# A change to a kernel

A Trainium2 kernel in Tile. Each change is traced through the code before it is run; then its result is given, and at the end why.

## The inputs

From the reference program:

~~~python
D_MODEL = 1024
BATCH = 1
SEQ = 256
DEPTH = 2
N_A = DEPTH // 2
N_B = DEPTH - N_A
D_FF = ((8 * D_MODEL // 3 + 127) // 128) * 128
FFN_RES_SCALE = 0.5
D_A = 2 * D_MODEL
CHUNK = 128
SGU_GROUPS = 8
SGU_GROUP_DIM = D_A // SGU_GROUPS
SB_HEADS = 16
SB_HEAD_DIM = D_MODEL // SB_HEADS
SB_KV_HEADS = 4
SB_GROUP = SB_HEADS // SB_KV_HEADS
Q_BLOCK = 128
NORM_EPS = 1e-6
LN_EPS = 1e-5
kernel_name = "yoco_gmlp_stickbreak_macaron"
_drawn_inputs = setup_inputs
def setup_inputs(seed: int = 0) -> dict:
    key = jax.random.key(seed)
    ks = jax.random.split(key, 20)
    f32 = jnp.float32
    nrm = lambda k, shape, fan_in: jax.random.normal(k, shape, f32) * (fan_in ** -0.5)
    gain = lambda k, shape: 1.0 + 0.02 * jax.random.normal(k, shape, f32)
    HD = SB_HEADS * SB_HEAD_DIM
    KVD = SB_KV_HEADS * SB_HEAD_DIM
    return {
        "x": jax.random.normal(ks[0], (BATCH, SEQ, D_MODEL), f32),
        "ffn_norm": gain(ks[1], (DEPTH, 2, D_MODEL)),
        "ffn_w_in": nrm(ks[2], (DEPTH, 2, D_MODEL, 2 * D_FF), D_MODEL),
        "ffn_w_out": nrm(ks[3], (DEPTH, 2, D_FF, D_MODEL), D_FF),
        "mix_norm": gain(ks[4], (DEPTH, D_MODEL)),
        "a_w_in": nrm(ks[5], (N_A, D_MODEL, 2 * D_A), D_MODEL),
        "a_ln_g": gain(ks[6], (N_A, D_A)),
        "a_ln_b": 0.02 * jax.random.normal(ks[7], (N_A, D_A), f32),
        "a_w_s": 0.5 * nrm(ks[8], (N_A, SGU_GROUPS, CHUNK, CHUNK), CHUNK),
        "a_b_s": gain(ks[9], (N_A, SGU_GROUPS, CHUNK)),
        "a_w_out": nrm(ks[10], (N_A, D_A, D_MODEL), D_A),
        "kv_norm": gain(ks[11], (D_MODEL,)),
        "w_kv": nrm(ks[12], (D_MODEL, 2 * KVD), D_MODEL),
        "b_w_q": nrm(ks[13], (N_B, D_MODEL, HD), D_MODEL),
        "b_w_o": nrm(ks[14], (N_B, HD, D_MODEL), HD),
        "final_norm": gain(ks[15], (D_MODEL,)),
    }
def setup_inputs(seed=0):
    import zlib
    import numpy as np
    out = dict(_drawn_inputs(seed))
    spreads = {}
    factors = {'ffn_norm': 3.791,
     'mix_norm': 4.031,
     'a_ln_g': 33.464,
     'a_ln_b': 32.377,
     'a_b_s': 5.034,
     'kv_norm': 21.57,
     'final_norm': 8.105}
    for name, (base, spread) in spreads.items():
        noise = np.random.default_rng([zlib.crc32(name.encode()), seed]).standard_normal(out[name].shape)
        drawn = base * np.exp(spread * noise) if base else spread * noise
        out[name] = __import__('jax').numpy.asarray(drawn.astype(out[name].dtype))
    for name, factor in factors.items():
        out[name] = (out[name] * factor).astype(out[name].dtype)
    return out
~~~

## The kernel

This version passes the check below.

~~~python
from contextlib import ExitStack
import concourse.bass as bass
import concourse.tile as tile
from concourse import mybir
from concourse.masks import make_identity
from concourse._compat import with_exitstack
F32 = mybir.dt.float32
F32R = mybir.dt.float32r
I32 = mybir.dt.int32
AF = mybir.ActivationFunctionType
ALU = mybir.AluOpType
PSUM = bass.MemoryType.PSUM
P = 128
T = 256
D = 1024
KC = D // P
DFF = 2816
NPAIR = DFF // 256
DA = 2048
UNIT = 1024
RMS_EPS = 1e-6
LN_EPS = 1e-5
RAW_AHEAD = 7
SPLIT_AHEAD = 5
WARM = 6, 10
ATT_STEPS = (
    "z0 p0 q2 z1 t0 z2 p1 v0 p2 t1 z3 v1 t2 q3 p3 z4 p4 y o0 z5 v2 "
    "t3 o1 p5 z6 v3 p6 t4 o2 z7 v4 t5 o3 p7 v5 t6 o4 v6 t7 o5 v7 o6 o7"
)
class Weights:
    def __init__(self, tc, raw_pool, hi_pool, lo_pool):
        self.nc = tc.nc
        self.keep_order = tc.keep_in_program_order
        self.strict = False
        self.behind = 0
        self.piece = UNIT
        self.pools = raw_pool, hi_pool, lo_pool
        self.sources = []
        self.raw = {}
        self.parts = {}
        self.loaded = 0
        self.split = 0
    def add(self, source):
        self.sources.append(source)
        return len(self.sources) - 1
    def order(self, ins):
        return self.keep_order(ins) if self.strict else ins
    def run_to(self, load, split):
        nc = self.nc
        while self.loaded < min(load, len(self.sources)):
            i = self.loaded
            raw = self.pools[0].tile([P, UNIT], F32, tag="raw", name=f"raw{i}")
            src = self.sources[i]
            view = raw if len(src.shape) == 2 else raw.rearrange("p (k c) -> p k c", k=src.shape[1])
            nc.sync.dma_start(view, src)
            self.raw[i] = raw
            self.loaded += 1
        while self.split < min(split, len(self.sources)):
            i = self.split
            raw = self.raw.pop(i)
            hi = self.pools[1].tile([P, UNIT], F32R, tag="whi", name=f"whi{i}")
            lo = self.pools[2].tile([P, UNIT], F32R, tag="wlo", name=f"wlo{i}")
            for c in range(0, UNIT, self.piece):
                cc = slice(c, c + self.piece)
                ins = nc.scalar.copy(hi[:, cc], raw[:, cc])
                self.order(ins)
                ins = nc.vector.tensor_sub(lo[:, cc], raw[:, cc], hi[:, cc].bitcast(F32))
                self.order(ins)
                if self.behind:
                    self.keep_order(ins)
                    self.behind -= 1
            self.parts[i] = hi, lo
            self.split += 1
    def get(self, i, inner):
        self.run_to(i + 1 + RAW_AHEAD, i + 1 + min(SPLIT_AHEAD, 2 + i // 2))
        hi, lo = self.parts.pop(i)
        if inner == UNIT:
            return hi, lo
        return tuple(t.rearrange("p (k c) -> p k c", c=inner) for t in (hi, lo))
@with_exitstack
def trunk(
    ctx: ExitStack,
    tc: tile.TileContext,
    x,
    ffn_norm,
    ffn_w_in,
    ffn_w_out,
    mix_norm,
    a_w_in,
    a_ln_g,
    a_ln_b,
    a_w_s,
    a_b_s,
    a_w_out,
    kv_norm,
    w_kv,
    b_w_q,
    b_w_o,
    final_norm,
    out,
):
    nc = tc.nc
    x = x[0]
    out = out[0]
    const = ctx.enter_context(tc.tile_pool(name="const", bufs=1))
    act = ctx.enter_context(tc.tile_pool(name="act", bufs=1))
    rawp = ctx.enter_context(tc.tile_pool(name="rawp", bufs=7))
    hip = ctx.enter_context(tc.tile_pool(name="hip", bufs=9))
    lop = ctx.enter_context(tc.tile_pool(name="lop", bufs=9))
    hp = ctx.enter_context(tc.tile_pool(name="hp", bufs=4))
    scr = ctx.enter_context(tc.tile_pool(name="scr", bufs=8))
    small = ctx.enter_context(tc.tile_pool(name="small", bufs=3))
    pg = ctx.enter_context(tc.tile_pool(name="pg", bufs=4, space=PSUM))
    py = ctx.enter_context(tc.tile_pool(name="py", bufs=4, space=PSUM))
    def gbank(name):
        return pg.tile([P, 512], F32, tag="pg", name=name)
    def ybank(name):
        return py.tile([P, 512], F32, tag="py", name=name)
    def scratch(name, width=512):
        return scr.tile([P, width], F32, tag="scr", name=name, padded_shape=[P, 516])
    def mm3(o, a, b, first, last):
        (ah, al), (bh, bl) = a, b
        nc.tensor.matmul(o, al, bh, start=first, stop=False, skip_group_check=True)
        nc.tensor.matmul(o, ah, bl, start=False, stop=False, skip_group_check=True)
        nc.tensor.matmul(o, ah, bh, start=False, stop=last, skip_group_check=True)
    def split(o_hi, o_lo, src):
        nc.scalar.copy(o_hi, src)
        nc.vector.tensor_sub(o_lo, src, o_hi.bitcast(F32))
    U_STEPS = [("in", 0), ("in", 1)]
    for j in range(2, 8):
        U_STEPS += [("in", j), ("mix", j - 2)]
        if j >= 3:
            U_STEPS += [("out", j - 3)]
    U_STEPS += [("mix", 6), ("out", 5), ("mix", 7), ("out", 6), ("out", 7)]
    W = Weights(tc, rawp, hip, lop)
    def cols(w, c0, kh):
        return w[kh * 512 : (kh + 1) * 512, c0 : c0 + 256].rearrange("(k p) c -> p k c", p=P)
    def rows(w, r0):
        return w[r0 : r0 + P, :]
    def plan_in_out(n, ins, w_out):
        steps = {}
        for j in range(n + 1):
            if j < n:
                steps["in", j] = [[W.add(cols(w, c0 + 256 * j, kh)) for w, c0 in ins] for kh in range(2)]
            if j:
                steps["out", j - 1] = [W.add(rows(w_out, 256 * (j - 1) + P * m)) for m in range(2)]
        return steps
    def plan_ffn(i, s):
        return plan_in_out(NPAIR, [(ffn_w_in[i, s], 0), (ffn_w_in[i, s], DFF)], ffn_w_out[i, s])
    plan00 = plan_ffn(0, 0)
    plan_v = [[W.add(cols(a_w_in[0], DA + 256 * j, kh)) for kh in range(2)] for j in range(8)]
    plan_u = {}
    for step in U_STEPS:
        kind, j = step
        if kind == "in":
            plan_u[step] = [W.add(cols(a_w_in[0], 256 * j, kh)) for kh in range(2)]
        elif kind == "out":
            plan_u[step] = [W.add(rows(a_w_out[0], 256 * j + P * m)) for m in range(2)]
    plan01 = plan_ffn(0, 1)
    plan_kv = [[W.add(cols(w_kv, 256 * j, kh)) for kh in range(2)] for j in range(2)]
    plan10 = plan_ffn(1, 0)
    plan_q = [[W.add(cols(b_w_q[0], 256 * j, kh)) for kh in range(2)] for j in range(4)]
    plan_o = [W.add(rows(b_w_o[0], P * b)) for b in range(8)]
    plan11 = plan_ffn(1, 1)
    xin = {}
    for hf in range(2):
        for tt in range(2):
            xin[tt, hf] = scratch(f"xin{tt}{hf}")
            nc.sync.dma_start(xin[tt, hf], x[tt * P : (tt + 1) * P, hf * 512 : (hf + 1) * 512])
        W.run_to(2 + 2 * hf, 0)
    ROWS = [[("ffn", ffn_norm.rearrange("a b (c p) -> (a b c) p", p=P))]]
    ROWS.append(
        [
            ("mix", mix_norm.rearrange("a (c p) -> (a c) p", p=P)),
            ("kv", kv_norm.rearrange("(c p) -> c p", p=P)),
            ("lng", a_ln_g.rearrange("a (c p) -> (a c) p", p=P)),
            ("lnb", a_ln_b.rearrange("a (c p) -> (a c) p", p=P)),
        ]
    )
    gT = [const.tile([P, sum(a.shape[0] for _, a in r)], F32, name=f"gT{i}") for i, r in enumerate(ROWS)]
    rowsb = [const.tile([t.shape[1], P], F32, name=f"rows{i}") for i, t in enumerate(gT)]
    gain_at = {}
    for i, group in enumerate(ROWS):
        r0 = 0
        for name, ap in group:
            n = ap.shape[0]
            gain_at[name] = gT[i], r0
            r0 += n
    def load_gains(i):
        for name, ap in ROWS[i]:
            r0 = gain_at[name][1]
            nc.scalar.dma_start(rowsb[i][r0 : r0 + ap.shape[0], :], ap)
    load_gains(0)
    ident = const.tile([P, P], F32, name="ident")
    make_identity(nc, ident)
    ones = const.tile([P, P], F32, name="ones")
    nc.vector.memset(ones, 1.0)
    table = const.tile([P, 1], F32, name="table")
    nc.scalar.activation(table, ones[:, :1], AF.Silu)
    def warm_up(n):
        bank = gbank("warm")
        for _ in range(n):
            W.order(nc.tensor.matmul(bank[:, :P], ones, ones, start=True, stop=True))
    def transpose_gains(i):
        n = gT[i].shape[1]
        pgain = gbank(f"pgain{i}")
        nc.tensor.transpose(pgain[:, :n], rowsb[i], ident[:n, :n])
        nc.vector.tensor_copy(gT[i], pgain[:, :n])
    def gain(name, i):
        t, c = gain_at[name]
        return t[:, c + i : c + i + 1]
    xT = act.tile([P, KC, T], F32, name="xT")
    xnh = act.tile([P, KC, T], F32R, name="xnh")
    xnl = act.tile([P, KC, T], F32R, name="xnl")
    acc = act.tile([P, T], F32, name="acc")
    rb = act.tile([P, T], F32, name="rb")
    rT = act.tile([P, 2], F32, name="rT")
    diag = act.tile([P, 2, P], F32, name="diag")
    def prepare(d, gains, sq=True):
        for (name, i), h, l in gains:
            g = gain(name, i * KC + d)
            W.order(nc.scalar.activation(h[:, d, :], xT[:, d, :], AF.Copy, scale=g))
            W.order(
                nc.vector.scalar_tensor_tensor(
                    l[:, d, :], xT[:, d, :], g, h[:, d, :].bitcast(F32), ALU.mult, ALU.subtract
                )
            )
        if sq:
            square(d)
    def square(d):
        if d == 0:
            nc.scalar.activation(acc, xT[:, d, :], AF.Square)
        else:
            s = scratch(f"sq{d}", T)
            nc.scalar.activation(s, xT[:, d, :], AF.Square)
            nc.gpsimd.tensor_add(acc, acc, s)
    eps = const.tile([P, 1], F32, name="eps")
    nc.vector.memset(eps, RMS_EPS)
    def newton(o, root, v, w):
        nc.vector.reciprocal(o, root)
        nc.vector.tensor_mul(w, o, o)
        nc.vector.scalar_tensor_tensor(w, w, -0.5, v, ALU.mult, ALU.mult)
        nc.vector.scalar_tensor_tensor(o, w, 1.5, o, ALU.add, ALU.mult)
    class Rms:
        def __init__(self, tag):
            self.tag = tag
        def columns(self):
            self.bank = ybank(f"pst{self.tag}")
            p = self.bank[:, T : T + 2]
            for tt in range(2):
                nc.tensor.matmul(
                    p[:, tt : tt + 1], acc[:, tt * P : (tt + 1) * P], ones[:, :1], start=True, stop=True
                )
            v = small.tile([P, 2], F32, tag="var", name=f"var{self.tag}")
            w = small.tile([P, 2], F32, tag="root", name=f"root{self.tag}")
            nc.scalar.activation(w, p, AF.Sqrt, scale=1.0 / D, bias=eps)
            tc.keep_in_program_order(nc.vector.tensor_scalar(v, p, 1.0 / D, RMS_EPS, ALU.mult, ALU.add))
            newton(rT, w, v, w)
            for tt in range(2):
                nc.vector.tensor_scalar_mul(diag[:, tt, :], ident, rT[:, tt : tt + 1])
            W.behind = 1
        def rows(self):
            nc.tensor.matmul(self.bank[:, :T], ones, diag, start=True, stop=True)
            nc.scalar.copy(rb, self.bank[:, :T])
            W.strict = False
    def load_x(hf):
        for d in range(hf * 4, hf * 4 + 4):
            ptr = ybank(f"ptr{d}")
            for tt in range(2):
                W.order(
                    nc.tensor.transpose(
                        ptr[:, tt * P : (tt + 1) * P], xin[tt, hf][:, (d % 4) * P : (d % 4 + 1) * P], ident
                    )
                )
            if d % 2:
                W.order(nc.vector.tensor_copy(xT[:, d, :], ptr[:, :T]))
            else:
                W.order(nc.scalar.copy(xT[:, d, :], ptr[:, :T]))
        for d in range(hf * 4, hf * 4 + 4):
            prepare(d, [(("ffn", 0), xnh, xnl)], False)
            if d % 2 == 0:
                s = scratch(f"sqx{d}", T) if d else acc
                nc.gpsimd.tensor_mul(s, xT[:, d, :], xT[:, d, :])
                if d:
                    nc.gpsimd.tensor_add(acc, acc, s)
            if d == 2:
                W.piece = 512
                W.run_to(0, 1)
                W.piece = UNIT
        W.run_to(0, 2)
        for d in range(hf * 4 + 1, hf * 4 + 4, 2):
            square(d)
    W.strict = True
    warm_up(WARM[0])
    transpose_gains(0)
    load_x(0)
    warm_up(WARM[1])
    def bc2(ap):
        return ap.unsqueeze(1).broadcast_to([P, 2, ap.shape[1]])
    def pair(ap):
        return ap.rearrange("p (m t) -> p m t", m=2)
    class Residual:
        def __init__(self, tag):
            self.banks = [ybank(f"y{tag}{i}") for i in range(4)]
        def at(self, d):
            return self.banks[d // 2][:, (d % 2) * T : (d % 2 + 1) * T]
        def add(self, w, h, first, last, ds=range(KC)):
            for d in ds:
                mm3(
                    self.at(d), tuple(t[:, d * P : (d + 1) * P] for t in w), h, first and d % 2 == 0, last
                )
    def close(y, tail, head, scale, gains):
        w, h = tail[0]
        y.add(w, h, False, False, range(head))
        for d in range(KC):
            for n, (w, h) in enumerate(tail):
                if n or d >= head:
                    y.add(w, h, False, n == len(tail) - 1, [d])
            nc.vector.scalar_tensor_tensor(
                xT[:, d, :], y.at(d), scale, xT[:, d, :], ALU.mult, ALU.add
            )
            prepare(d, gains)
    def project(outs, ids, xs, mid={}, by_bank=False):
        groups = []
        for kh in range(2):
            group = [(kh, b, i) for b, i in zip(outs, ids[kh])]
            groups += [[g] for g in group] if by_bank else [group]
        for n, group in enumerate(groups):
            ws = [(kh, b, W.get(i, 256)) for kh, b, i in group]
            for k4 in range(4):
                for kh, b, w in ws:
                    k = kh * 4 + k4
                    for m in range(2):
                        mm3(
                            b[:, m * T : (m + 1) * T],
                            tuple(t[:, k4, m * P : (m + 1) * P] for t in w),
                            tuple(t[:, k, :] for t in xs),
                            k == 0 and m == 0,
                            k == KC - 1,
                        )
            if n + 1 in mid:
                mid[n + 1]()
    def project_rows(o, ids, xs, mid={}):
        for kh in range(2):
            w = W.get(ids[kh], 256)
            for k4 in range(4):
                k = kh * 4 + k4
                for tt in range(2):
                    mm3(
                        o[:, tt * T : (tt + 1) * T],
                        tuple(t[:, k, tt * P : (tt + 1) * P] for t in xs),
                        tuple(t[:, k4, :] for t in w),
                        k == 0 and tt == 0,
                        k == KC - 1,
                    )
            if kh + 1 in mid:
                mid[kh + 1]()
    XN = (xnh, xnl)
    def ffn_in(tag, j, ids, mid={}, by_bank=False):
        banks = [gbank(f"g{tag}_{j}"), gbank(f"u{tag}_{j}")]
        project(banks, ids, XN, mid, by_bank)
        gs = scratch(f"gs{tag}_{j}")
        us = scratch(f"us{tag}_{j}")
        nc.vector.tensor_mul(pair(gs), pair(banks[0]), bc2(rb))
        nc.scalar.activation(gs, gs, AF.Silu)
        nc.vector.tensor_mul(pair(us), pair(banks[1]), bc2(rb))
        nc.vector.tensor_mul(us, us, gs)
        hh = hp.tile([P, 512], F32R, tag="hh", name=f"hh{tag}_{j}")
        hl = hp.tile([P, 512], F32R, tag="hl", name=f"hl{tag}_{j}")
        split(hh, hl, us)
        return hh, hl
    def chunk(h, m):
        return tuple(t[:, m * T : (m + 1) * T] for t in h)
    def ffn(tag, plan, gains, mid={}, by_bank=False, extra={}):
        hs = {0: ffn_in(tag, 0, plan["in", 0], mid, by_bank), 1: ffn_in(tag, 1, plan["in", 1])}
        y = Residual(tag)
        for j in range(NPAIR - 2):
            h = hs.pop(j)
            for m in range(2):
                y.add(W.get(plan["out", j][m], UNIT), chunk(h, m), j == 0 and m == 0, False)
            if j in extra:
                extra[j]()
            hs[j + 2] = ffn_in(tag, j + 2, plan["in", j + 2])
        tail = [
            (W.get(plan["out", j][m], UNIT), chunk(hs[j], m)) for j in (NPAIR - 2, NPAIR - 1) for m in range(2)
        ]
        y.add(*tail[0], False, False)
        close(y, tail[1:], 6, 0.5, gains)
    sgu = ExitStack()
    sg = sgu.enter_context(tc.tile_pool(name="sgu", bufs=1))
    wsT = sg.tile([P, 8, P], F32, name="wsT")
    bias = sg.tile([P, 16, P], F32, name="bias")
    wsbs = sg.tile([P, 2, UNIT], F32, tag="vsb", name="wsbs", padded_shape=[P, 2, DA])
    def load_spatial():
        load_gains(1)
        nc.sync.dma_start(
            wsbs[:, 0, :].rearrange("t (g s) -> t g s", g=8), a_w_s[0].rearrange("g t s -> t g s")
        )
        nc.sync.dma_start(
            wsbs[:, 1, :], a_b_s[0].rearrange("g t -> (g t)").unsqueeze(0).broadcast_to([P, UNIT])
        )
    ws3 = wsbs[:, 0, :].rearrange("t (g s) -> t g s", g=8)
    def spatial_weights(hf):
        gg = slice(hf * 4, hf * 4 + 4)
        nc.gpsimd.affine_select(
            ws3[:, gg],
            ws3[:, gg],
            pattern=[[0, 4], [-1, P]],
            compare_op=ALU.is_ge,
            fill=0.0,
            base=0,
            channel_multiplier=1,
        )
        pt = gbank(f"pws{hf}")
        for g in range(4):
            nc.tensor.transpose(pt[:, g * P : (g + 1) * P], ws3[:, hf * 4 + g, :], ident)
        nc.vector.tensor_copy(wsT[:, gg, :], pt.rearrange("s (g t) -> s g t", g=4))
    def spatial_bias(hf):
        pr = gbank(f"prs{hf}")
        nc.tensor.matmul(pr, ones, wsT[:, hf * 4 : hf * 4 + 4, :], start=True, stop=True)
        for c in range(hf * 8, hf * 8 + 8):
            g = c // 2
            nc.vector.scalar_tensor_tensor(
                bias[:, c, :],
                pr[:, (g % 4) * P : (g % 4 + 1) * P],
                gain("lnb", c),
                wsbs[:, 1, g * P : (g + 1) * P],
                ALU.mult,
                ALU.add,
            )
    norm = Rms("x")
    ffn(
        "a",
        plan00,
        [(("mix", 0), xnh, xnl)],
        {1: lambda: load_x(1), 3: norm.columns, 4: norm.rows},
        True,
        {
            0: load_spatial,
            2: lambda: transpose_gains(1),
            3: lambda: spatial_weights(0),
            4: lambda: spatial_weights(1),
            5: lambda: spatial_bias(0),
            6: lambda: spatial_bias(1),
        },
    )
    vsb = sg.tile([P, 2, DA], F32, tag="vsb", name="vsb")
    stats = small.tile([P, 2, 8, 6], F32, tag="bn", name="bn", bufs=1)
    def v_out(j, bank):
        for tt in range(2):
            o = vsb[:, tt, 256 * j : 256 * (j + 1)]
            nc.scalar.activation(
                o, bank[:, tt * T : (tt + 1) * T], AF.Gelu_apprx_tanh, scale=rT[:, tt : tt + 1]
            )
            nc.vector.bn_stats(stats[:, tt, j, :], o)
    first = [gbank(f"v{j}") for j in range(2)]
    norm = Rms("m0")
    project_rows(first[0], plan_v[0], XN, {2: norm.columns})
    project_rows(first[1], plan_v[1], XN, {2: norm.rows})
    for j in range(2):
        v_out(j, first[j])
    for j in range(2, 8):
        bank = gbank(f"v{j}")
        project_rows(bank, plan_v[j], XN)
        v_out(j, bank)
    mv = small.tile([P, 2, 2], F32, tag="mv", name="mv", bufs=1)
    for tt in range(2):
        nc.vector.bn_aggr(mv[:, tt, :], stats[:, tt, :, :])
    lv = small.tile([P, 2], F32, tag="var", name="lv")
    nc.vector.tensor_scalar_add(lv, mv[:, :, 1], LN_EPS)
    lr = small.tile([P, 2], F32, tag="lr", name="lr")
    lw = small.tile([P, 2], F32, tag="lw", name="lw")
    nc.scalar.activation(lw, lv, AF.Sqrt)
    newton(lr, lw, lv, lw)
    for hf in range(2):
        for tt in range(2):
            o = vsb[:, tt, hf * 1024 : (hf + 1) * 1024]
            nc.vector.tensor_scalar(o, o, mv[:, tt, 0:1], lr[:, tt : tt + 1], ALU.subtract, ALU.mult)
    def u_in(j):
        bank = gbank(f"uu{j}")
        project([bank], [[i] for i in plan_u["in", j]], XN)
        u = sg.tile([P, 512], F32, tag="u", name=f"usb{j}", bufs=4)
        nc.vector.tensor_mul(pair(u), pair(bank), bc2(rb))
        nc.scalar.activation(u, u, AF.Gelu_apprx_tanh)
        return u
    def mix(j, u):
        bank = gbank(f"mix{j}")
        s = scratch(f"mx{j}")
        for m in range(2):
            c = 2 * j + m
            for n in range(2):
                nc.tensor.matmul(
                    bank[:, m * T + n * P : m * T + (n + 1) * P],
                    vsb[:, n, c * P : (c + 1) * P],
                    wsT[:, j, :],
                    start=True,
                    stop=True,
                )
            nc.vector.scalar_tensor_tensor(
                s[:, m * T : (m + 1) * T].rearrange("p (n t) -> p n t", n=2),
                bank[:, m * T : (m + 1) * T].rearrange("p (n t) -> p n t", n=2),
                gain("lng", c),
                bc2(bias[:, c, :]),
                ALU.mult,
                ALU.add,
            )
        nc.vector.tensor_mul(s, s, u)
        hh = hp.tile([P, 512], F32R, tag="hh", name=f"hhs{j}")
        hl = hp.tile([P, 512], F32R, tag="hl", name=f"hls{j}")
        split(hh, hl, s)
        return hh, hl
    us = {}
    hs = {}
    y = Residual("s")
    tail = []
    for kind, j in U_STEPS:
        if kind == "in":
            us[j] = u_in(j)
        elif kind == "mix":
            hs[j] = mix(j, us.pop(j))
        else:
            h = hs.pop(j)
            for m in range(2):
                w = W.get(plan_u["out", j][m], UNIT)
                if (j, m) < (7, 0):
                    y.add(w, chunk(h, m), j == 0 and m == 0, False)
                else:
                    tail.append((w, chunk(h, m)))
    close(y, tail, 0, 1.0, [(("ffn", 1), xnh, xnl)])
    sgu.close()
    att = ExitStack()
    at = att.enter_context(tc.tile_pool(name="att", bufs=1))
    kz = [at.tile([P, 4, 2, T], F32R, name=f"kz{p}") for p in "hl"]
    vd = [at.tile([P, 2, 4, 2, 64], F32R, name=f"vd{p}") for p in "hl"]
    xkh = at.tile([P, KC, T], F32R, tag="bigh", name="xkh")
    xkl = at.tile([P, KC, T], F32R, tag="bigl", name="xkl")
    for t in kz:
        nc.gpsimd.memset(t.bitcast(F32), 0.0)
    norm = Rms("f1")
    ffn("b", plan01, [(("kv", 0), xkh, xkl), (("ffn", 2), xnh, xnl)], {1: norm.columns, 2: norm.rows})
    XK = (xkh, xkl)
    bank = gbank("kT")
    norm = Rms("f2")
    project([bank], [[i] for i in plan_kv[0]], XK, {2: norm.columns})
    vbank = gbank("v")
    project_rows(vbank, plan_kv[1], XK, {2: norm.rows})
    kf = scratch("kf")
    nc.vector.tensor_mul(pair(kf), pair(bank), bc2(rb))
    for r in range(2):
        rr = slice(r * 64, (r + 1) * 64)
        split(kz[0][rr, r::2, r, :], kz[1][rr, r::2, r, :], pair(kf)[rr])
        oo = slice((1 - r) * 64, (2 - r) * 64)
        for t in kz:
            nc.gpsimd.dma_start(t[oo, r::2, 1 - r, :].bitcast(F32), t[rr, r::2, r, :].bitcast(F32))
    vf = scratch("vf")
    for tt in range(2):
        nc.vector.tensor_scalar_mul(
            vf[:, tt * T : (tt + 1) * T], vbank[:, tt * T : (tt + 1) * T], rT[:, tt : tt + 1]
        )
        src = vf[:, tt * T : (tt + 1) * T].rearrange("p (h e) -> p h e", h=4)
        for r in range(2):
            split(vd[0][:, tt, :, r, :], vd[1][:, tt, :, r, :], src)
    ffn("c", plan10, [(("mix", 1), xnh, xnl)])
    rb8 = act.tile([P, T], F32, name="rb8")
    oT = [at.tile([P, KC, T], F32R, tag=f"big{p}", name=f"oT{p}") for p in "hl"]
    def q_out(j, bank):
        qf = scratch(f"qf{j}")
        nc.vector.tensor_mul(pair(qf), pair(bank), bc2(rb8))
        qh = hp.tile([P, 512], F32R, tag="hh", name=f"qh{j}")
        ql = hp.tile([P, 512], F32R, tag="hl", name=f"ql{j}")
        split(qh, ql, qf)
        return qh, ql
    def q_in(j):
        bank = ybank(f"q{j}")
        project([bank], [[i] for i in plan_q[j]], XN)
        return q_out(j, bank)
    def weights_of(b, q):
        kv = b // 2
        m = b % 2
        got = []
        for tt in range(2):
            S = P * (tt + 1)
            bank = gbank(f"z{b}_{tt}")
            z = bank[:, : 2 * S].rearrange("p (h s) -> p h s", h=2)
            mm3(
                z,
                tuple(t[:, m * T + tt * P : m * T + (tt + 1) * P] for t in q),
                tuple(t[:, kv, :, :S] for t in kz),
                True,
                True,
            )
            beta = scratch(f"beta{b}_{tt}", 2 * S).rearrange("p (h s) -> p h s", h=2)
            keep = scratch(f"keep{b}_{tt}", 2 * (S + 1)).rearrange("p (h s) -> p h s", h=2)
            nc.gpsimd.memset(keep[:, :, S : S + 1], 1.0)
            nc.scalar.activation(keep[:, :, :S], z, AF.Sigmoid, scale=-1.0)
            nc.scalar.activation(beta, z, AF.Sigmoid)
            got.append((beta, keep))
        for tt, (beta, keep) in enumerate(got):
            S = P * (tt + 1)
            for t, fill in ((keep, 1.0), (beta, 0.0)):
                dg = t[:, :, S - P : S]
                nc.gpsimd.affine_select(
                    dg, dg, pattern=[[0, 2], [-1, P]], compare_op=ALU.is_gt, fill=fill, base=0, channel_multiplier=1
                )
        return got
    def products_of(got):
        for tt, (beta, keep) in enumerate(got):
            S = P * (tt + 1)
            for h in range(2):
                rev = keep[:, h, :S][:, ::-1]
                nc.vector.tensor_tensor_scan(rev, rev, rev, 1.0, ALU.mult, ALU.bypass)
            (nc.vector if tt else nc.gpsimd).tensor_mul(beta, beta, keep[:, :, 1 : S + 1])
        return [beta for beta, _ in got]
    def transposed(b, a):
        t0 = gbank(f"at0_{b}")
        t1 = gbank(f"at1_{b}")
        for h in range(2):
            nc.tensor.transpose(t0[:, h * T : h * T + P], a[0][:, h, :], ident)
            nc.tensor.transpose(t0[:, h * T + P : (h + 1) * T], a[1][:, h, :P], ident)
            nc.tensor.transpose(t1[:, h * P : (h + 1) * P], a[1][:, h, P:], ident)
        a0 = [hp.tile([P, 512], F32R, tag=f"h{p}", name=f"a0{p}{b}") for p in "hl"]
        a1 = [hp.tile([P, T], F32R, tag=f"a1{p}", name=f"a1{p}{b}", bufs=2) for p in "hl"]
        split(a0[0], a0[1], t0)
        split(a1[0], a1[1], t1[:, :T])
        return a0, a1
    def values_of(b, a0, a1):
        kv = b // 2
        bank = gbank(f"o{b}")
        mm3(bank, tuple(t[:, 0, kv, :, :] for t in vd), tuple(a0), True, False)
        mm3(
            pair(bank)[:, :, P:],
            tuple(t[:, 1, kv, :, :] for t in vd),
            tuple(t.rearrange("p (h t) -> p h t", h=2) for t in a1),
            False,
            True,
        )
        for r in range(2):
            rr = slice(r * 64, (r + 1) * 64)
            split(oT[0][rr, b, :], oT[1][rr, b, :], bank[rr, r * T : (r + 1) * T])
    qs, es, aw, at2 = {}, {}, {}, {}
    norm = Rms("m1")
    first = [ybank(f"q{j}") for j in range(2)]
    project([first[0]], [[i] for i in plan_q[0]], XN, {2: norm.columns})
    project([first[1]], [[i] for i in plan_q[1]], XN, {1: norm.rows})
    nc.vector.tensor_scalar_mul(rb8, rb, 0.125)
    for j in range(2):
        qs[j] = q_out(j, first[j])
    y = None
    tail = []
    def att_step(kind, b):
        if kind == "q":
            qs[b] = q_in(b)
        elif kind == "z":
            es[b] = weights_of(b, qs[b // 2])
        elif kind == "p":
            aw[b] = products_of(es.pop(b))
        elif kind == "t":
            at2[b] = transposed(b, aw.pop(b))
        elif kind == "v":
            values_of(b, *at2.pop(b))
        elif kind == "o":
            w = W.get(plan_o[b], UNIT)
            h = (oT[0][:, b, :], oT[1][:, b, :])
            if b < 6:
                y.add(w, h, b == 0, False)
            else:
                tail.append((w, h))
    for step in ATT_STEPS.split():
        if step == "y":
            y = Residual("o")
        else:
            att_step(step[0], int(step[1]))
    close(y, tail, 0, 1.0, [(("ffn", 3), xnh, xnl)])
    att.close()
    fin = ctx.enter_context(tc.tile_pool(name="fin", bufs=1))
    gf = fin.tile([P, D], F32, name="gf")
    nc.sync.dma_start(gf, final_norm.unsqueeze(0).broadcast_to([P, D]))
    xo = fin.tile([P, 2, D], F32, name="xo")
    def back():
        for tt in range(2):
            for hf in range(2):
                bank = gbank(f"xb{tt}{hf}")
                for c in range(4):
                    nc.tensor.transpose(
                        bank[:, c * P : (c + 1) * P], xT[:, hf * 4 + c, tt * P : (tt + 1) * P], ident
                    )
                nc.scalar.copy(xo[:, tt, hf * 512 : (hf + 1) * 512], bank)
    norm = Rms("f3")
    hs = {0: ffn_in("d", 0, plan11["in", 0], {1: norm.columns, 2: norm.rows}), 1: ffn_in("d", 1, plan11["in", 1])}
    back()
    banks = [ybank(f"yo{i}") for i in range(4)]
    def out_add(w, h, first, last, tts):
        for tt in tts:
            for hf in range(2):
                mm3(
                    banks[tt * 2 + hf],
                    tuple(t[:, tt * P : (tt + 1) * P] for t in h),
                    tuple(t[:, hf * 512 : (hf + 1) * 512] for t in w),
                    first,
                    last,
                )
    for j in range(NPAIR - 2):
        h = hs.pop(j)
        for m in range(2):
            out_add(W.get(plan11["out", j][m], UNIT), chunk(h, m), j == 0 and m == 0, False, range(2))
        hs[j + 2] = ffn_in("d", j + 2, plan11["in", j + 2])
    tail = [
        (W.get(plan11["out", j][m], UNIT), chunk(hs[j], m)) for j in (NPAIR - 2, NPAIR - 1) for m in range(2)
    ]
    out_add(*tail[0], False, False, range(2))
    pieces = [slice(512, 768), slice(0, 512), slice(768, 1024)]
    for tt in range(2):
        ss = small.tile([P, 3], F32, tag="ss", name=f"ss{tt}")
        v = small.tile([P, 3], F32, tag="fv", name=f"fv{tt}")
        for i, cc in enumerate(pieces):
            bank = banks[tt * 2 + cc.start // 512][:, cc.start % 512 : cc.start % 512 + cc.stop - cc.start]
            for n, (w, h) in enumerate(tail[1:]):
                mm3(
                    bank,
                    tuple(t[:, tt * P : (tt + 1) * P] for t in h),
                    tuple(t[:, cc] for t in w),
                    False,
                    n == 2,
                )
            o = xo[:, tt, cc]
            nc.vector.scalar_tensor_tensor(o, bank, 0.5, o, ALU.mult, ALU.add)
            junk = scratch(f"junk{tt}{i}", cc.stop - cc.start)
            nc.scalar.activation(junk, o, AF.Square, accum_out=ss[:, i : i + 1])
            nc.gpsimd.tensor_mul(o, o, gf[:, cc])
            nc.vector.scalar_tensor_tensor(
                v[:, i : i + 1], ss[:, i : i + 1], 1.0 / D, v[:, i - 1 : i] if i else eps, ALU.mult, ALU.add
            )
        r = small.tile([P, 2], F32, tag="fr", name=f"fr{tt}")
        root = small.tile([P, 1], F32, tag="fw", name=f"fw{tt}")
        nc.scalar.activation(root, v[:, 2:3], AF.Sqrt)
        newton(r[:, 0:1], root, v[:, 2:3], r[:, 1:2])
        for i, cc in enumerate(pieces):
            o = xo[:, tt, cc]
            if i == 1:
                nc.vector.tensor_scalar_mul(o, o, r[:, 0:1])
            else:
                nc.scalar.mul(o, o, r[:, 0:1])
        for hf in range(2):
            cc = slice(hf * 512, (hf + 1) * 512)
            nc.sync.dma_start(out[tt * P : (tt + 1) * P, cc], xo[:, tt, cc])
_INS = ['x', 'ffn_norm', 'ffn_w_in', 'ffn_w_out', 'mix_norm', 'a_w_in', 'a_ln_g', 'a_ln_b', 'a_w_s',
        'a_b_s', 'a_w_out', 'kv_norm', 'w_kv', 'b_w_q', 'b_w_o', 'final_norm']
_OUTS = [((1, T, D), 'float32')]
def kernel(**inputs):
    import numpy as _np
    import concourse.bacc as _bacc
    import concourse.tile as _tile
    from concourse import mybir as _mybir
    from concourse.bass_utils import run_bass_kernel_spmd as _run
    nc = _bacc.Bacc("TRN2", target_bir_lowering=False, num_devices=1)
    arrays, args = {}, []
    for name in _INS:
        a = _np.ascontiguousarray(inputs[name])
        arrays[f"in_{name}_dram"] = a
        args.append(nc.dram_tensor(f"in_{name}_dram", a.shape, _mybir.dt.from_np(a.dtype), kind="ExternalInput").ap())
    for i, (shape, dtype) in enumerate(_OUTS):
        dt = _mybir.dt.from_np(_np.dtype(dtype))
        args.append(nc.dram_tensor(f"out_{i}_dram", shape, dt, kind="ExternalOutput").ap())
    with _tile.TileContext(nc) as tc:
        trunk(tc, *args)
    r = _run(nc, [arrays], core_ids=[0])
    got = tuple(r.results[0][f"out_{i}_dram"] for i in range(len(_OUTS)))
    return got[0]
~~~

## The check

Each version is built for the chip and then run in the instruction-level simulator with its race detector on. The run must end, and the outputs must be finite and agree with the reference within bounds. A version can fail by a data race, a semaphore race, a deadlock, NaN or inf, wrong values, a read of memory that it has not written, or a refusal by the build. The simulator fills memory that was never written with NaN and refuses most reads of bytes that still belong to an earlier tile. Tile gives a tile its slot at its first write; tiles of one tag take their slots in the order in which the code first writes them, while other ready work may be reordered; a deadlock over slots is found when the kernel is built. The race detector takes semaphore waits and drains, with what follows from them, as order. Queue order serves between TensorE's matmuls and transposes, except in the row-tile case below; on another engine it does not order a compute instruction's write after an earlier compute instruction's read, whatever the distance. It also counts as data races, when nothing orders them, two engines on one PSUM bank and 32-partition quadrant, reads included; two matmuls from different row tiles of one tiling mode into one bank and quadrant; and two Pool instructions in which different Q7 cores both read or both write the same 16 partitions, the cores being counted from each operand's start partition. A wait on an engine's compute instruction covers its earlier compute instructions. Most reads of SBUF or PSUM bytes last written under another tensor's name are refused, padding included.

## Change 1, to the kernel above

~~~diff
--- before.py
+++ after.py
@@ -20,8 +20,8 @@
 UNIT = 1024
 RMS_EPS = 1e-6
 LN_EPS = 1e-5
-RAW_AHEAD = 7
-SPLIT_AHEAD = 5
+RAW_AHEAD = 5
+SPLIT_AHEAD = 4
 WARM = 6, 10
 ATT_STEPS = (
     "z0 p0 q2 z1 t0 z2 p1 v0 p2 t1 z3 v1 t2 q3 p3 z4 p4 y o0 z5 v2 "
@@ -104,20 +104,22 @@
     out = out[0]
     const = ctx.enter_context(tc.tile_pool(name="const", bufs=1))
     act = ctx.enter_context(tc.tile_pool(name="act", bufs=1))
-    rawp = ctx.enter_context(tc.tile_pool(name="rawp", bufs=7))
-    hip = ctx.enter_context(tc.tile_pool(name="hip", bufs=9))
-    lop = ctx.enter_context(tc.tile_pool(name="lop", bufs=9))
-    hp = ctx.enter_context(tc.tile_pool(name="hp", bufs=4))
-    scr = ctx.enter_context(tc.tile_pool(name="scr", bufs=8))
+    rawp = ctx.enter_context(tc.tile_pool(name="rawp", bufs=5))
+    hip = ctx.enter_context(tc.tile_pool(name="hip", bufs=7))
+    lop = ctx.enter_context(tc.tile_pool(name="lop", bufs=7))
     small = ctx.enter_context(tc.tile_pool(name="small", bufs=3))
-    pg = ctx.enter_context(tc.tile_pool(name="pg", bufs=4, space=PSUM))
-    py = ctx.enter_context(tc.tile_pool(name="py", bufs=4, space=PSUM))
+    psum = ExitStack()
+    scr = psum.enter_context(tc.tile_pool(name="scr", bufs=8))
+    hp = psum.enter_context(tc.tile_pool(name="hp", bufs=4))
+    pg = psum.enter_context(tc.tile_pool(name="pg", bufs=4, space=PSUM))
+    py = psum.enter_context(tc.tile_pool(name="py", bufs=4, space=PSUM))
+    pools = {"g": pg, "y": py, "scr": scr}
     def gbank(name):
-        return pg.tile([P, 512], F32, tag="pg", name=name)
+        return pools["g"].tile([P, 512], F32, tag="pg", name=name)
     def ybank(name):
-        return py.tile([P, 512], F32, tag="py", name=name)
+        return pools["y"].tile([P, 512], F32, tag="py", name=name)
     def scratch(name, width=512):
-        return scr.tile([P, width], F32, tag="scr", name=name, padded_shape=[P, 516])
+        return pools["scr"].tile([P, width], F32, tag="scr", name=name, padded_shape=[P, 516])
     def mm3(o, a, b, first, last):
         (ah, al), (bh, bl) = a, b
         nc.tensor.matmul(o, al, bh, start=first, stop=False, skip_group_check=True)
@@ -161,7 +163,9 @@
     plan10 = plan_ffn(1, 0)
     plan_q = [[W.add(cols(b_w_q[0], 256 * j, kh)) for kh in range(2)] for j in range(4)]
     plan_o = [W.add(rows(b_w_o[0], P * b)) for b in range(8)]
-    plan11 = plan_ffn(1, 1)
+    plan11 = [
+        [[W.add(cols(ffn_w_in[1, 1], c0 + 256 * j, kh)) for c0 in (0, DFF)] for kh in range(2)] for j in range(NPAIR)
+    ]
     xin = {}
     for hf in range(2):
         for tt in range(2):
@@ -672,77 +676,202 @@
             att_step(step[0], int(step[1]))
     close(y, tail, 0, 1.0, [(("ffn", 3), xnh, xnl)])
     att.close()
+    psum.close()
+    pools["g"] = ctx.enter_context(tc.tile_pool(name="pi", bufs=1, space=PSUM))
+    pools["y"] = ctx.enter_context(tc.tile_pool(name="pq", bufs=7, space=PSUM))
+    pools["scr"] = ctx.enter_context(tc.tile_pool(name="scrd", bufs=5))
     fin = ctx.enter_context(tc.tile_pool(name="fin", bufs=1))
+    fm = ctx.enter_context(tc.tile_pool(name="fm", bufs=2))
     gf = fin.tile([P, D], F32, name="gf")
     nc.sync.dma_start(gf, final_norm.unsqueeze(0).broadcast_to([P, D]))
     xo = fin.tile([P, 2, D], F32, name="xo")
+    class Forms:
+        def __init__(self, w):
+            self.w = w
+            self.raw = {}
+            self.parts = {}
+        def block(self, j, m, n):
+            r = 256 * j + P * m
+            return self.w[r : r + P, n * 512 : (n + 1) * 512]
+        def load(self, j):
+            t = fm.tile([P, 3, 512], F32, tag="raw", name=f"fraw{j}")
+            for s, (m, n) in enumerate(((1, 1), (0, 0), (1, 0))):
+                nc.sync.dma_start(t[:, s, :], self.block(j, m, n))
+            self.raw[j] = t
+        def split(self, j, step, s0, s1):
+            t = self.raw[j]
+            n = s1 - s0
+            h = fm.tile([P, n, 512], F32R, tag=f"h{step}", bufs=1 + (step < 2), name=f"fh{step}_{j}")
+            l = fm.tile([P, n, 512], F32R, tag=f"l{step}", bufs=1 + (step < 2), name=f"fl{step}_{j}")
+            nc.scalar.copy(h, t[:, s0:s1, :])
+            nc.vector.tensor_sub(l, t[:, s0:s1, :], h.bitcast(F32))
+            return [(h[:, i, :], l[:, i, :]) for i in range(n)]
+        def first(self, j):
+            p = self.parts[j] = {}
+            p["B22"], p["B11"], p["B21"] = self.split(j, 0, 0, 3)
+            nc.gpsimd.dma_start(
+                self.raw[j][:, 0:2, :],
+                self.block(j, 0, 1).unsqueeze(1).broadcast_to([P, 2, 512]),
+                accum_op=ALU.add,
+            )
+        def second(self, j):
+            p = self.parts[j]
+            p["R3"], p["R1"] = self.split(j, 1, 0, 2)
+            t = self.raw[j]
+            nc.gpsimd.dma_start(t[:, 1, :], self.block(j, 1, 1), accum_op=ALU.add)
+            nc.gpsimd.dma_start(t[:, 2, :], t[:, 1, :], accum_op=ALU.add)
+        def third(self, j):
+            p = self.parts[j]
+            p["R2"], p["R4"] = self.split(j, 2, 1, 3)
+            del self.raw[j]
+    SLOT = {"A11": 0, "A22": 1, "A12": 2, "S1": 3, "S2": 4, "S3": 5, "S4": 6}
+    PRODUCTS = {
+        1: ("A11", "B11"),
+        2: ("A12", "B21"),
+        3: ("S4", "B22"),
+        4: ("A22", "R4"),
+        5: ("S1", "R1"),
+        6: ("S2", "R2"),
+        7: ("S3", "R3"),
+    }
+    forms = Forms(ffn_w_out[1, 1])
+    wd = {}
+    fs = {}
+    def in_half(j, m, bank):
+        for kh in range(2):
+            if m == 0:
+                wd[kh] = [W.get(i, 256) for i in plan11[j][kh]]
+            for k4 in range(4):
+                k = kh * 4 + k4
+                for n, w in enumerate(wd[kh]):
+                    mm3(
+                        bank[:, n * T : (n + 1) * T],
+                        tuple(t[:, k4, m * P : (m + 1) * P] for t in w),
+                        (xnh[:, k, :], xnl[:, k, :]),
+                        k == 0 and n == 0,
+                        k == KC - 1,
+                    )
+        if m == 0:
+            fs[j] = fm.tile([P, 8, P], F32, tag="fs", name=f"fs{j}", bufs=1)
+        gu = scratch(f"gud{j}_{m}")
+        nc.vector.tensor_mul(pair(gu), pair(bank), bc2(rb))
+        nc.scalar.activation(gu[:, :T], gu[:, :T], AF.Silu)
+        nc.vector.tensor_mul(fs[j][:, 2 * m : 2 * m + 2, :], pair(gu[:, :T]), pair(gu[:, T:]))
+        if m:
+            f = fs.pop(j)
+            nc.vector.tensor_sub(f[:, 4, :], f[:, 2, :], f[:, 0, :])
+            nc.vector.tensor_add(f[:, 5, :], f[:, 4, :], f[:, 1, :])
+            nc.vector.tensor_sub(f[:, 6, :], f[:, 0, :], f[:, 1, :])
+            nc.vector.tensor_sub(f[:, 7, :], f[:, 3, :], f[:, 5, :])
+            h = fm.tile([P, 7, P], F32R, tag="fsh", name=f"fsh{j}")
+            l = fm.tile([P, 7, P], F32R, tag="fsl", name=f"fsl{j}")
+            split(h, l, f[:, 1:, :])
+            fs[j] = h, l
     def back():
         for tt in range(2):
             for hf in range(2):
-                bank = gbank(f"xb{tt}{hf}")
+                bank = ybank(f"xb{tt}{hf}")
                 for c in range(4):
                     nc.tensor.transpose(
                         bank[:, c * P : (c + 1) * P], xT[:, hf * 4 + c, tt * P : (tt + 1) * P], ident
                     )
                 nc.scalar.copy(xo[:, tt, hf * 512 : (hf + 1) * 512], bank)
+    q = {}
+    def out_add(j, which, last=False, cc=slice(0, 512)):
+        for n in which:
+            a, b = PRODUCTS[n]
+            s = SLOT[a]
+            mm3(
+                q[n][:, cc],
+                tuple(t[:, s, :] for t in fs[j]),
+                tuple(t[:, cc] for t in forms.parts[j][b]),
+                j == 0,
+                last,
+            )
     norm = Rms("f3")
-    hs = {0: ffn_in("d", 0, plan11["in", 0], {1: norm.columns, 2: norm.rows}), 1: ffn_in("d", 1, plan11["in", 1])}
+    forms.load(0)
+    in_half(0, 0, gbank("i0_0"))
+    norm.columns()
+    norm.rows()
+    forms.first(0)
+    forms.load(1)
+    in_half(0, 1, ybank("i0_1"))
     back()
-    banks = [ybank(f"yo{i}") for i in range(4)]
-    def out_add(w, h, first, last, tts):
-        for tt in tts:
-            for hf in range(2):
-                mm3(
-                    banks[tt * 2 + hf],
-                    tuple(t[:, tt * P : (tt + 1) * P] for t in h),
-                    tuple(t[:, hf * 512 : (hf + 1) * 512] for t in w),
-                    first,
-                    last,
-                )
-    for j in range(NPAIR - 2):
-        h = hs.pop(j)
-        for m in range(2):
-            out_add(W.get(plan11["out", j][m], UNIT), chunk(h, m), j == 0 and m == 0, False, range(2))
-        hs[j + 2] = ffn_in("d", j + 2, plan11["in", j + 2])
-    tail = [
-        (W.get(plan11["out", j][m], UNIT), chunk(hs[j], m)) for j in (NPAIR - 2, NPAIR - 1) for m in range(2)
-    ]
-    out_add(*tail[0], False, False, range(2))
-    pieces = [slice(512, 768), slice(0, 512), slice(768, 1024)]
-    for tt in range(2):
-        ss = small.tile([P, 3], F32, tag="ss", name=f"ss{tt}")
-        v = small.tile([P, 3], F32, tag="fv", name=f"fv{tt}")
-        for i, cc in enumerate(pieces):
-            bank = banks[tt * 2 + cc.start // 512][:, cc.start % 512 : cc.start % 512 + cc.stop - cc.start]
-            for n, (w, h) in enumerate(tail[1:]):
-                mm3(
-                    bank,
-                    tuple(t[:, tt * P : (tt + 1) * P] for t in h),
-                    tuple(t[:, cc] for t in w),
-                    False,
-                    n == 2,
-                )
-            o = xo[:, tt, cc]
-            nc.vector.scalar_tensor_tensor(o, bank, 0.5, o, ALU.mult, ALU.add)
-            junk = scratch(f"junk{tt}{i}", cc.stop - cc.start)
-            nc.scalar.activation(junk, o, AF.Square, accum_out=ss[:, i : i + 1])
-            nc.gpsimd.tensor_mul(o, o, gf[:, cc])
-            nc.vector.scalar_tensor_tensor(
-                v[:, i : i + 1], ss[:, i : i + 1], 1.0 / D, v[:, i - 1 : i] if i else eps, ALU.mult, ALU.add
-            )
+    forms.second(0)
+    for j in range(1, NPAIR):
+        in_half(j, 0, gbank(f"i{j}_0"))
+        forms.first(j)
+        forms.third(j - 1)
+        if j == 1:
+            q = {n: ybank(f"q{n}") for n in range(1, 8)}
+        if j + 1 < NPAIR:
+            forms.load(j + 1)
+        out_add(j - 1, (1, 2, 3, 5))
+        in_half(j, 1, gbank(f"i{j}_1"))
+        forms.second(j)
+        if j + 1 < NPAIR:
+            out_add(j - 1, (7, 6, 4))
+    forms.third(NPAIR - 1)
+    def at(tt, n):
+        return xo[:, tt, n * 512 : (n + 1) * 512]
+    def add(o, a, scale, b):
+        nc.vector.scalar_tensor_tensor(o, a, scale, b, ALU.mult, ALU.add)
+    ss = {tt: small.tile([P, 4], F32, tag="ss", name=f"ss{tt}") for tt in range(2)}
+    def square(tt, i, cc):
+        junk = scratch(f"junk{tt}{i}", cc.stop - cc.start)
+        o = xo[:, tt, cc]
+        nc.scalar.activation(junk, o, AF.Square, accum_out=ss[tt][:, i : i + 1])
+        nc.gpsimd.tensor_mul(o, o, gf[:, cc])
+    def finish(tt, n):
+        v = small.tile([P, 1], F32, tag="fv", name=f"fv{tt}")
         r = small.tile([P, 2], F32, tag="fr", name=f"fr{tt}")
         root = small.tile([P, 1], F32, tag="fw", name=f"fw{tt}")
-        nc.scalar.activation(root, v[:, 2:3], AF.Sqrt)
-        newton(r[:, 0:1], root, v[:, 2:3], r[:, 1:2])
-        for i, cc in enumerate(pieces):
-            o = xo[:, tt, cc]
-            if i == 1:
-                nc.vector.tensor_scalar_mul(o, o, r[:, 0:1])
-            else:
-                nc.scalar.mul(o, o, r[:, 0:1])
-        for hf in range(2):
-            cc = slice(hf * 512, (hf + 1) * 512)
-            nc.sync.dma_start(out[tt * P : (tt + 1) * P, cc], xo[:, tt, cc])
+        nc.vector.reduce_sum(v, ss[tt][:, :n], axis=mybir.AxisListType.X)
+        nc.vector.tensor_scalar(v, v, 1.0 / D, RMS_EPS, ALU.mult, ALU.add)
+        nc.scalar.activation(root, v, AF.Sqrt)
+        newton(r[:, 0:1], root, v, r[:, 1:2])
+        nc.vector.tensor_scalar_mul(at(tt, 0), at(tt, 0), r[:, 0:1])
+        nc.scalar.mul(at(tt, 1), at(tt, 1), r[:, 0:1])
+        for h in range(2):
+            nc.sync.dma_start(out[tt * P : (tt + 1) * P, h * 512 : (h + 1) * 512], at(tt, h))
+    def rest(n, cc=slice(0, 512)):
+        if n in (7, 6, 4):
+            out_add(NPAIR - 2, (n,), False, cc)
+        out_add(NPAIR - 1, (n,), True, cc)
+    t1 = scratch("t1")
+    t5 = scratch("t5")
+    t6 = scratch("t6")
+    t7 = scratch("t7")
+    rest(1)
+    nc.scalar.mul(t1, q[1], 0.5)
+    rest(6)
+    nc.vector.tensor_add(at(1, 0), at(1, 0), t1)
+    nc.vector.scalar_tensor_tensor(
+        t6, q[6], 0.5, t1, ALU.mult, ALU.subtract
+    )
+    rest(5)
+    nc.vector.tensor_add(at(1, 1), at(1, 1), t6)
+    nc.scalar.mul(t5, q[5], 0.5)
+    rest(2)
+    add(at(1, 0), q[2], 0.5, at(1, 0))
+    square(1, 0, slice(0, 512))
+    nc.vector.tensor_sub(at(1, 1), at(1, 1), t5)
+    rest(3)
+    add(at(1, 1), q[3], 0.5, at(1, 1))
+    square(1, 1, slice(512, 1024))
+    rest(7)
+    add(t7, q[7], 0.5, t6)
+    nc.vector.tensor_add(at(0, 1), at(0, 1), t7)
+    nc.vector.tensor_sub(at(0, 1), at(0, 1), t5)
+    square(0, 0, slice(512, 1024))
+    nc.vector.tensor_sub(at(0, 0), at(0, 0), t7)
+    finish(1, 2)
+    for i in range(2):
+        cc = slice(i * 256, (i + 1) * 256)
+        rest(4, cc)
+        add(xo[:, 0, cc], q[4][:, cc], 0.5, xo[:, 0, cc])
+        square(0, 1 + i, cc)
+    finish(0, 3)
 _INS = ['x', 'ffn_norm', 'ffn_w_in', 'ffn_w_out', 'mix_norm', 'a_w_in', 'a_ln_g', 'a_ln_b', 'a_w_s',
         'a_b_s', 'a_w_out', 'kv_norm', 'w_kv', 'b_w_q', 'b_w_o', 'final_norm']
 _OUTS = [((1, T, D), 'float32')]
~~~

### Trace

1. The hunks, in order.
   - `RAW_AHEAD` 7→5, `SPLIT_AHEAD` 5→4; `rawp` 7→5, `hip` and `lop` 9→7.
   - `scr`, `hp`, `pg`, `py` move into an ExitStack `psum`; helpers go through `pools`.
   - `plan11` keeps only the input weights of the last FFN.
   - After `psum.close()`: PSUM pools `pi` (1 bank) and `pq` (7), `scrd` (5 slots), `fin`, `fm`.
   - `Forms`: w_out blocks, accumulating DMAs, tags `raw`, `h0..h2`, `l0..l2`.
   - `in_half`: SwiGLU half, operand sums, tags `fs`, `fsh`, `fsl`.
   - `out_add`, the main loop, and the tail with `rest`, `square`, `finish`.

2. Does the smaller weight ring stall? The widest holder is `in_half`: four tiles i..i+3 live through m=1, and `get(i+3)` splits up to tile i+7. Seven slots give tile i+7 the slot of tile i, released by the m=1 matmuls. Those read only tiles already split, so they can run. Raw: by the end of `get(0)` tiles 0..5 are loaded into 5 slots; raw5 needs raw0, already split in `load_x(0)` by `W.run_to(0, 1)`. In the strict part `get(3)` splits through tile 6, exactly seven. Closed.

3. Space after `psum.close()`, in bytes per partition.
   - const 128+224+4·512+2·32 = 2464; act 3·8192+4·1024+32 = 28704.
   - weights (5+7+7)·4096 = 77824; small 8·96+384+32 = 1184.
   - `scrd` 5·2080 = 10400; `fin` 4096+8192 = 12288.
   - `fm`: raw 12288, step 0 24576, step 1 16384, step 2 8192, fs 4096, fsh+fsl 14336; sum 79872.
   - Total 212736 against about 208 KiB. The attention phase of the old kernel adds up to 212832 by the same count and builds. It fits. PSUM is 1+7 = 8 banks.

4. Is the algebra right? Columns of `fs` are 2m+tt. Write a=f1, b=f3, c=f0, d=f2. Then f4=d−c, f5=a+d−c, f6=c−a, f7=b−f5; slots 0..6 of `fsh` are a, d, b, S1, S2, S3, S4, matching `SLOT`. The weight forms are R3=B22+B12, R1=B11+B12, R2=R1+B22, R4=R2+B21.
   - at(1,0): P1+P2 = aB11+bB21.
   - at(1,1): P6−P1−P5+P3 = aB12+bB22.
   - at(0,1): P7+P6−P1−P5 = cB12+dB22.
   - at(0,0): P4−(P7+P6−P1) = cB11+dB21.
   All four hold.

5. Are the accumulating DMAs legal and ordered? They are issued from `nc.gpsimd`, and the Trainium skill (DMA: Bandwidth & Descriptors) ties accumulation to SWDGE, which this is, and warns that an access of the same bytes in between loses data. The destination is a tracked tile: the reading split, then the write, then the next accumulate conflict in order, so waits are generated. A broadcast source may repeat. Closed.

6. PSUM rotation: `pq` takes pst, i0_1 and four xb banks, then q1..q7 take all seven; the earlier ones have their last readers before. Each q product has one bank; `j == 0` starts on the full 512 columns, so splitting columns later with start False only adds. Names: `square`, `at` and `add` are redefined after their last old use.

7. Now the `fm` tags, with NPAIR = 11. `bufs=1 + (step < 2)` gives two slots to h0/l0 and h1/l1, and one slot to h2/l2.
   - raw: `load(j+1)` needs raw j−1, whose last reader is `third(j-1)`, written earlier. Fine.
   - h0: `first(j+1)` needs B of j−1, read in `out_add(j-1, (1, 2, 3, 5))` of trip j. Fine.
   - h1: `second(j+1)` needs R3/R1 of j−1, read by (5) and (7) in trip j. Fine.
   - h2, first trips: `third(0)` in trip 1, read by `out_add(0, (7, 6, 4))` at its end; `third(1)` in trip 2 follows. Middle trip j=5: `third(4)` needs the readers of fh2_3, issued at the end of trip 4. Fine.

8. h2 on the last trip, j=10. `third(9)` writes fh2_9 and fl2_9. The line `if j + 1 < NPAIR:` is 11 < 11, false, so `out_add(9, (7, 6, 4))` is not issued. Then `forms.third(NPAIR - 1)` asks for fh2_10 in the single h2 slot, still held by fh2_9. The readers of fh2_9 are product 6 (R2) and product 4 (R4) of j=9, both deferred into `rest`.

9. Can reordering let those readers go first? `rest(6)` issues `out_add(9, (6,))`, ready, then `out_add(10, (6,))`, which reads R2 of fh2_10 and must wait. Product 4 of j=9 reads other operands and bank q4, so its first column half might be pulled ahead. The question is whether all readers of fh2_9 can finish without fh2_10.

10. The last loop decides. For i=0, cc = 0..256: `out_add(9, (4,), False, cc)`, then `out_add(10, (4,), True, cc)`, which reads R4 of fh2_10, then `add(xo[:, 0, cc], q[4][:, cc], ...)` on VectorE. For i=1, cc = 256..512: `out_add(9, (4,), ...)` again reads R4 of fh2_9 and writes the same bank q4. The VectorE read of q4 at i=0 and this TensorE write at i=1 are two engines on one bank, and the Trainium skill (PSUM — Partial Sum Buffer) says such an overlap collides even at disjoint columns; Tile serializes any same-bank pair of two engines within a tensor. So the i=1 write waits for the i=0 read.

11. The chain: fh2_10's first write waits for the release of fh2_9; that waits for product 4 of j=9, columns 256..512; that waits for the VectorE read of q4 columns 0..256; that waits for product 4 of j=10, columns 0..256, which reads fh2_10. This is a cycle, and no reordering breaks it. fl2 carries the same cycle.

12. Remaining places: `scrd` holds t1, t6, t5, t7 plus junk in five slots, with t1 released after t6 is formed. `fsh` has two slots for j=9 and 10, both live, no third asked for. `ss` columns 0..2 are written before `reduce_sum(:n)`. These close.

13. Weighing: space is tight but fits, the algebra is right, the accumulates are ordered. The single-slot step-2 tag with the last trip's deferred products forms a slot cycle on every schedule, which the build's scheduling should meet before any run. A deadlock is forecast.

Verdict before the run: it deadlocks (chance of passing: 5 in 100).

### Result

The version deadlocked.

~~~text
DeadlockException: Deadlock detected!
Tile fh2_10_11712 (needed by I-11714, InstTensorCopy from kernel.py::706) is waiting for a slot of tag 'h2' of pool 'fm' (bufs=1); all of that tag's slots are held by fh2_9_11629.
If the tiles on a line above must be live at the same time, raise bufs= for their tag or give some of them another tag.
  line 893, in kernel: with _tile.TileContext(nc) as tc:
~~~

## Trying a fix

Steps 8 to 11 found it: `fh2_10` waits for the one `h2` slot, held by `fh2_9`, whose products 6 and 4 sit in `rest`; here they are moved ahead of `third(10)`. Another ordering slip, mended too: `in_half(0, 0, ...)` reads `rb` before `norm.rows()` writes it.

~~~diff
--- before.py
+++ after.py
@@ -738,5 +738,5 @@
     wd = {}
     fs = {}
-    def in_half(j, m, bank):
+    def in_half(j, m, bank, mid={}):
         for kh in range(2):
             if m == 0:
@@ -752,4 +752,6 @@
                         k == KC - 1,
                     )
+            if kh + 1 in mid:
+                mid[kh + 1]()
         if m == 0:
             fs[j] = fm.tile([P, 8, P], F32, tag="fs", name=f"fs{j}", bufs=1)
@@ -791,7 +793,5 @@
     norm = Rms("f3")
     forms.load(0)
-    in_half(0, 0, gbank("i0_0"))
-    norm.columns()
-    norm.rows()
+    in_half(0, 0, gbank("i0_0"), {1: norm.columns, 2: norm.rows})
     forms.first(0)
     forms.load(1)
@@ -810,6 +810,5 @@
         in_half(j, 1, gbank(f"i{j}_1"))
         forms.second(j)
-        if j + 1 < NPAIR:
-            out_add(j - 1, (7, 6, 4))
+        out_add(j - 1, (7, 6, 4) if j + 1 < NPAIR else (6, 4))
     forms.third(NPAIR - 1)
     def at(tt, n):
@@ -836,5 +835,5 @@
             nc.sync.dma_start(out[tt * P : (tt + 1) * P, h * 512 : (h + 1) * 512], at(tt, h))
     def rest(n, cc=slice(0, 512)):
-        if n in (7, 6, 4):
+        if n == 7:
             out_add(NPAIR - 2, (n,), False, cc)
         out_add(NPAIR - 1, (n,), True, cc)
~~~

All readers of `fh2_9` and `fl2_9` now precede the last `third` and need nothing from it. Product 7 may stay deferred, since `h1` has two slots. Each product is still added once per j, and no space is added. The norm now runs inside the first half, as it did in `project`; its ordered split takes a seventh weight tile, which fits. Remaining risks are the accumulating DMAs and a fault in the tail that the deadlock hid. Chance of passing: 84 in 100.

The patched version passed the check.

The run confirms that the slot cycle was the only fault that stopped the build; on a chip the patched version was not run. Moving products 6 and 4 of j=9 ahead of `third(10)` cures the cycle. It gives up their deferral into `rest`, with the column halving of that product 4. The `mid` hunk mends a real read of the previous norm's `rb`.

## Why change 1 failed

A tag's single slot is released only after its last reader, so no reader may depend on the tile that waits for the slot. This is Tile's slot rule, joined here by its ordering of two engines on one PSUM bank. In trips 1 to 9, `out_add(j - 1, (7, 6, 4))` at the end of each trip protected the single slot.

For the other ordering slip, Tile takes a read's value from the writes before it in program order.

On a chip. The build stops while the instructions are being ordered, so no program exists and nothing reaches a chip.

The trace in hindsight. Steps 8 to 11 decided it: the false guard on trip 10, the single slot and the deferred readers. The message does not name the matmul chain of steps 10 and 11, which comes from the code.

Step 4 checks the products and sums but not the factor `rb`. In the failing version `in_half(0, 0, ...)` multiplies by it before `norm.rows()` renews it, and no step of the trace looks at that order.

Step 12 is loose: for tt=1 only columns 0 and 1 of `ss` are written, and `finish(1, 2)` reads just those, so the check still closes. Step 6 counts `add` among the redefined names, but before this change `add` existed only as a method of `Weights` and `Residual`, so nothing is replaced.

The totals of step 3, 212736 and 212832 bytes, recount correctly. The passing run settles the doubts on space, algebra and accumulating DMAs for the simulator.

To carry over. When a software-pipelined loop skips its consumer on the last trip and finishes it after the loop, recount the live generations of each tag there against its slots. The build deadlocks if the last reader of every held slot that could be freed waits on the tile that needs one of those slots.
